# A change to a kernel

A Trainium2 kernel in Tile. Each change is traced through the code before it is run; then its result is given, and at the end why.

## The inputs

From the reference program:

~~~python
D_MODEL = 1024
BATCH = 1
SEQ = 512
DEPTH = 1
ATTN_HEADS = 8
ATTN_HD = 64
ATTN_WIDTH = ATTN_HEADS * ATTN_HD
DILATED_PATTERNS = ((128, 1), (512, 4), (2048, 16))
ATTN_BLOCK = 128
DN_HEADS = 4
DN_KD = 128
DN_VD = 128
DN_QK_WIDTH = DN_HEADS * DN_KD
DN_V_WIDTH = DN_HEADS * DN_VD
DN_CONV_DIM = 2 * DN_QK_WIDTH + DN_V_WIDTH
CONV_K = 4
DN_CHUNK = 64
D_MIX = ATTN_WIDTH + DN_V_WIDTH
IN_SPLITS = (ATTN_WIDTH, 2 * ATTN_WIDTH, 3 * ATTN_WIDTH,
             3 * ATTN_WIDTH + DN_CONV_DIM,
             3 * ATTN_WIDTH + DN_CONV_DIM + DN_V_WIDTH,
             3 * ATTN_WIDTH + DN_CONV_DIM + DN_V_WIDTH + DN_HEADS)
IN_COLS = 3 * ATTN_WIDTH + DN_CONV_DIM + DN_V_WIDTH + 2 * DN_HEADS
N_EXPERTS = 32
TOP_K = 4
D_EXPERT = 1024
SWIGLU_LIMIT = 7.0
SWIGLU_ALPHA = 1.702
MOE_BLOCK = 128
NORM_EPS = 1e-6
kernel_name = 'hybrid_dilated_attn_gdn_moe_adaln'
_drawn_inputs = setup_inputs
def setup_inputs(seed: int = 0) -> dict:
    key = jax.random.key(seed)
    ks = jax.random.split(key, 20)
    D, L, E, F = D_MODEL, DEPTH, N_EXPERTS, D_EXPERT
    nrm = jax.random.normal
    return {
        'x': nrm(ks[0], (BATCH, SEQ, D), jnp.float32),
        'c': nrm(ks[1], (BATCH, D), jnp.float32),
        'w_ada': nrm(ks[2], (L, D, 6 * D), jnp.float32) * (0.5 * D ** -0.5),
        'b_ada': nrm(ks[3], (L, 6 * D), jnp.float32) * 0.02,
        'norm1_w': 1.0 + 0.05 * nrm(ks[4], (L, D), jnp.float32),
        'w_in': nrm(ks[5], (L, D, IN_COLS), jnp.float32) * (D ** -0.5),
        'conv_w': nrm(ks[6], (L, CONV_K, DN_CONV_DIM), jnp.float32) * 0.5,
        'A_log': jnp.log(jax.random.uniform(ks[7], (L, DN_HEADS), jnp.float32, 1.0, 16.0)),
        'dt_bias': jax.random.uniform(ks[8], (L, DN_HEADS), jnp.float32, -4.5, -2.5),
        'dn_norm_w': 1.0 + 0.05 * nrm(ks[9], (L, DN_VD), jnp.float32),
        'w_out': nrm(ks[10], (L, D_MIX, D), jnp.float32) * (D_MIX ** -0.5),
        'norm2_w': 1.0 + 0.05 * nrm(ks[11], (L, D), jnp.float32),
        'w_router': nrm(ks[12], (L, D, E), jnp.float32) * (D ** -0.5),
        'b_router': nrm(ks[13], (L, E), jnp.float32) * 0.01,
        'w1': nrm(ks[14], (L, E, D, 2 * F), jnp.float32) * (D ** -0.5),
        'b1': nrm(ks[15], (L, E, 2 * F), jnp.float32) * 0.01,
        'w2': nrm(ks[16], (L, E, F, D), jnp.float32) * (F ** -0.5),
        'b2': nrm(ks[17], (L, E, D), jnp.float32) * 0.01,
        'final_norm_w': 1.0 + 0.05 * nrm(ks[18], (D,), jnp.float32),
    }
def setup_inputs(seed=0):
    import zlib
    import numpy as np
    out = dict(_drawn_inputs(seed))
    spreads = {}
    factors = {'norm1_w': 3.339,
     'dn_norm_w': 4.469,
     'b_router': 30.47,
     'b1': 64.0,
     'b2': 64.0,
     'norm2_w': 5.017}
    for name, (base, spread) in spreads.items():
        noise = np.random.default_rng([zlib.crc32(name.encode()), seed]).standard_normal(out[name].shape)
        drawn = base * np.exp(spread * noise) if base else spread * noise
        out[name] = __import__('jax').numpy.asarray(drawn.astype(out[name].dtype))
    for name, factor in factors.items():
        out[name] = (out[name] * factor).astype(out[name].dtype)
    return out
~~~

## The kernel

This version passes the check below. Parts that the changes do not touch are left out, as marked.

~~~python
from contextlib import ExitStack, contextmanager
import math
import concourse.bass as bass
import concourse.tile as tile
from concourse import mybir
from concourse._compat import with_exitstack
F32 = mybir.dt.float32
F32R = mybir.dt.float32r
BF16 = mybir.dt.bfloat16
I32 = mybir.dt.int32
U32 = mybir.dt.uint32
AF = mybir.ActivationFunctionType
OP = mybir.AluOpType
AX = mybir.AxisListType
PSUM = bass.MemoryType.PSUM
DRAM = bass.MemoryType.DRAM
P = 128
T = 512
NTB = T // P
D = 1024
KT = D // P
NEG = -1.0e30
EPS = 1e-6
ALPHA = 1.702
GATE_MAX = 7.0 * ALPHA / (1.0 + math.exp(-7.0 * ALPHA))
Z0, DK0, DQ0, DV0 = 3072, 2048, 1536, 2560
ROOM = [128, 128, 64, 64, 96, 64, 64, 192, 32, 96, 32, 160, 64, 64, 128, 64, 128, 64, 96, 64, 96, 64, 96, 32, 96, 64, 96, 64,
        32, 96, 64, 64]
SLOTS = sorted(range(2, 32), key=lambda i: -ROOM[i]) + [0, 1]
ROUNDS = [[(2, o) for o in range(0, r - 63, 64)] + ([(4, r - 32)] if r % 64 else []) for r in ROOM]
COLS, RG = [], []
# ... lines 32 to 35 left out
def tile_block(ctx: ExitStack, tc, x, c, w_ada, b_ada, norm1_w, w_in, conv_w, A_log, dt_bias, dn_norm_w,
               w_out, norm2_w, w_router, b_router, w1, b1, w2, b2, final_norm_w, tab, out):
    nc = tc.nc
    V, S, G, PE = nc.vector, nc.scalar, nc.gpsimd, nc.tensor
    x = x.rearrange("b t d -> (b t) d")
    out = out.rearrange("b t d -> (b t) d")
    w_ada, w_in, w_out = w_ada[0], w_in[0], w_out[0]
    const = ctx.enter_context(tc.tile_pool(name="const", bufs=1))
    dram = ctx.enter_context(tc.tile_pool(name="dram", bufs=1, space=DRAM))
    psx = ctx.enter_context(ExitStack())
    psm = psx.enter_context(tc.tile_pool(name="psm", bufs=1, space=PSUM))
    wp = ctx.enter_context(tc.tile_pool(name="wp", bufs=1, reuse_waits="tile"))
    wx = ctx.enter_context(ExitStack())
    ws = wx.enter_context(tc.tile_pool(name="ws", bufs=1, reuse_waits="tile"))
    mp = wx.enter_context(tc.tile_pool(name="mp", bufs=1))
    hx = ctx.enter_context(ExitStack())
    hp = hx.enter_context(tc.tile_pool(name="hp", bufs=1))
    ex = ctx.enter_context(ExitStack())
    ep = ex.enter_context(tc.tile_pool(name="ep", bufs=1, side="right"))
    def rawtile():
        return wp.tile([P, 2080], F32, name="raw", bufs=2)
    def bank(name, n=4):
        return psm.tile([P, n, 512 // n], F32, name=name, tag="x", bufs=6)
    flat = lambda t: t.rearrange("p a b -> p (a b)")
    def behind(i, name):
        tc.add_manual_dep(i, name, mybir.DependencyInfo(mybir.DependencyClass.NoSync, mybir.DependencyReason.DATA),
                          reason="order")
    @contextmanager
    def in_order(*engines):
        traced = nc.cur_bb.bb.instructions
        seen = {i.name for i in traced}
        yield
        kinds = {e.engine for e in engines}
        before = {}
        for i in nc.cur_bb.bb.instructions:
            if i.name in seen or i.engine not in kinds:
                continue
            if i.engine in before:
                behind(i, before[i.engine])
            before[i.engine] = i.name
    ident = const.tile([P, P], F32, name="ident")
    nc.sync.dma_start(ident, tab[:, 0:P])
    rows = ep.tile([120, P], F32, name="rows")
    S.dma_start(rows[0:8], c.rearrange("o (k p) -> (o k) p", p=P))
    S.dma_start(rows[8:56], b_ada.rearrange("o (k p) -> (o k) p", p=P))
    S.dma_start(rows[56:64], norm1_w.rearrange("o (k p) -> (o k) p", p=P))
    S.dma_start(rows[64:72], norm2_w.rearrange("o (k p) -> (o k) p", p=P))
    S.dma_start(rows[72:120], conv_w.rearrange("o j (k p) -> (o j k) p", p=P))
    xn = ep.tile([P, NTB, D], F32, name="xn")
    for b in range(NTB):
        nc.sync.dma_start(xn[:, b], x[b * P:(b + 1) * P, :])
    ones = const.tile([P, P], F32, name="ones")
    V.memset(ones, 1.0)
    epsc = const.tile([P, 1], F32, name="epsc")
    V.memset(epsc, EPS)
    mhalf = const.tile([P, 16], F32, name="mhalf")
    V.memset(mhalf, -0.5)
    cols = const.tile([P, 120], F32, name="cols")
    cond = const.tile([P, KT], F32, name="cond")
    S.activation(cond, mhalf[:, 0:KT], AF.Silu)
    pt = bank("cols_ps")
    PE.transpose(pt[:, 0, :120], rows, ident[:120, :120])
    V.tensor_copy(cols, pt[:, 0, :120])
    S.activation(cond, cols[:, 0:8], AF.Silu)
    hH = hp.tile([P, KT, T], F32R, name="hH")
    hL = hp.tile([P, KT, T], F32R, name="hL")
    xT = ep.tile([P, KT, T], F32, name="xT")
    st = const.tile([P, 16], F32, name="st")
    for b in range(NTB):
        S.activation(hL[:, 2 * b:2 * b + 2].rearrange("p k t -> p (k t)"), xn[:, b], AF.Square,
                     accum_out=st[:, b:b + 1])
        V.tensor_scalar(st[:, 4 + b:5 + b], st[:, b:b + 1], 1.0 / D, EPS, op0=OP.mult, op1=OP.add)
        G.tensor_tensor(st[:, 12 + b:13 + b], st[:, 4 + b:5 + b], mhalf[:, :1], op=OP.pow)
        V.tensor_scalar(xn[:, b], xn[:, b], st[:, 12 + b:13 + b], None, op0=OP.mult)
        for half in range(2):
            pt = bank("xT_ps")
            for i in range(4):
                k = half * 4 + i
                PE.transpose(pt[:, i], xn[:, b, k * P:(k + 1) * P], ident)
            S.copy(xT[:, half * 4:half * 4 + 4, b * P:(b + 1) * P], pt)
    def split(t, n, eng=V, pool=ws):
        wh = pool.tile([P, 2080], F32R, name="wH", bufs=2 if pool is ws else 1)[:, :n]
        wl = pool.tile([P, 2080], F32R, name="wL", bufs=2 if pool is ws else 1)[:, :n]
        for cs in (slice(0, n // 2), slice(n // 2, n)):
            S.copy(wh[:, cs], t[:, cs])
            eng.tensor_tensor(wl[:, cs], t[:, cs], wh[:, cs].bitcast(F32), op=OP.subtract)
        return wh, wl
    def unit(col, w, eng=V, pool=ws):
        r = rawtile()[:, :KT * w]
        nc.sync.dma_start(r.rearrange("p (k n) -> p k n", k=KT),
                          w_in[:, col:col + w].rearrange("(k p) n -> p k n", p=P))
        wh, wl = split(r, KT * w, eng, pool)
        return wh.rearrange("p (k n) -> p k n", k=KT), wl.rearrange("p (k n) -> p k n", k=KT)
    z1w = unit(Z0 + 260, 260, G, ep)
    mod1 = const.tile([P, 16], F32, name="mod1")
    a1 = const.tile([P, KT], F32, name="a1")
    pz = [bank("z_ps", 1) for b in range(NTB)]
    first = [psm.tile([P, 512], F32, name="mm", bufs=2) for j in range(2)]
    def modulation(k0, n):
        w, m = n * P, 16 // n
        acc = ep.tile([P, 2, w], F32, name="acc", tag="acc2", bufs=2)
        for kk in range(0, KT, m // 2):
            r = ep.tile([P, 2048], F32, name="raw0", bufs=3).rearrange("p (k s n) -> p k s n", s=2, n=w)
            for s in range(2):
                c0 = s * D + k0 * P
                nc.sync.dma_start(r[:, :, s], w_ada[kk * P:(kk + m // 2) * P, c0:c0 + w].rearrange("(k p) n -> p k n", p=P))
            for i in range(m // 2):
                k = kk + i
                if k == 0:
                    V.tensor_scalar(acc, r[:, i], cond[:, 0:1], None, op0=OP.mult)
                else:
                    V.scalar_tensor_tensor(acc, r[:, i], cond[:, k:k + 1], acc, op0=OP.mult, op1=OP.add)
        pm = bank("acc_ps", 1)[:, 0, 0:2 * n].rearrange("p (s i) -> p s i", s=2)
        for s in range(2):
            o = 8 + 8 * s + k0
            PE.matmul(pm[:, s], rows, ident[:120, o:o + n], start=(s == 0), stop=False, skip_group_check=True)
        for s in range(2):
            for i in range(n):
                last = PE.matmul(pm[:, s, i:i + 1], acc[:, s, i * P:(i + 1) * P], ones[:, 0:1], start=False,
                                 stop=(s == 1 and i == n - 1), skip_group_check=True)
        S.copy(mod1.rearrange("p (s k) -> p s k", s=2)[:, :, k0:k0 + n], pm)
        ks = slice(k0, k0 + n)
        if k0 + n == KT:
            V.scalar_tensor_tensor(a1[:, ks], mod1[:, 8 + k0:8 + k0 + n], 1.0, cols[:, 56 + k0:56 + k0 + n],
                                   op0=OP.add, op1=OP.mult)
        else:
            for k in range(k0, k0 + n):
                n1 = cols[:, 56 + k:57 + k]
                S.activation(a1[:, k:k + 1], mod1[:, 8 + k:9 + k], AF.Identity, bias=n1, scale=n1)
        for k in range(k0, k0 + n):
            S.activation(hH[:, k], xT[:, k], AF.Identity, bias=mod1[:, k:k + 1], scale=a1[:, k:k + 1])
            if k0 in (0, KT - n):
                V.tensor_scalar(xT[:, k], xT[:, k], a1[:, k:k + 1], mod1[:, k:k + 1], op0=OP.mult, op1=OP.add)
                V.tensor_tensor(hL[:, k], xT[:, k], hH[:, k].bitcast(F32), op=OP.subtract)
            else:
                S.activation(xT[:, k], xT[:, k], AF.Identity, bias=mod1[:, k:k + 1], scale=a1[:, k:k + 1])
                G.tensor_tensor(hL[:, k], xT[:, k], hH[:, k].bitcast(F32), op=OP.subtract)
        return last.ins
    def z_products(k):
        wh, wl = z1w
        for b in range(NTB):
            bs = slice(b * P, (b + 1) * P)
            PE.matmul(pz[b][:, 0, :260], hH[:, k, bs], wh[:, k], start=(k == 0), stop=False)
            PE.matmul(pz[b][:, 0, :260], hH[:, k, bs], wl[:, k], start=False, stop=False)
        for b in range(NTB):
            PE.matmul(pz[b][:, 0, :260], hL[:, k, b * P:(b + 1) * P], wh[:, k], start=False, stop=(k == KT - 1))
    def k_products(k):
        wh, wl = k0w
        for j in range(2):
            js = slice(j * P, (j + 1) * P)
            PE.matmul(first[j], wl[:, k, js], hH[:, k], start=(k == 0), stop=False)
            PE.matmul(first[j], wh[:, k, js], hH[:, k], start=False, stop=False)
            PE.matmul(first[j], wh[:, k, js], hL[:, k], start=False, stop=(k == KT - 1))
    modulation(0, 2)
    r = rawtile()[:, :2048]
    nc.sync.dma_start(r.rearrange("p (k n) -> p k n", k=KT), w_in[:, DK0:DK0 + 256].rearrange("(k p) n -> p k n", p=P))
    wh, wl = (ws.tile([P, 2080], F32R, name=n, bufs=2)[:, :2048] for n in ("wH", "wL"))
    S.copy(wh, r)
    k0w = [t.rearrange("p (k n) -> p k n", k=KT) for t in (wh, wl)]
    def k_split(k):
        ns = slice(k * 256, k * 256 + 512)
        G.tensor_tensor(wl[:, ns], r[:, ns], wh[:, ns].bitcast(F32), op=OP.subtract)
    for k in range(0, KT, 2):
        k_split(k)
    z_products(0)
    z_products(1)
    for k in (2, 4, 6):
        with tc.issue_after(modulation(k, 2)):
            k_products(k - 2)
            k_products(k - 1)
            z_products(k)
            z_products(k + 1)
    k_products(6)
    k_products(7)
    tabc = const.tile([P, 165], F32, name="tabc")
    nc.sync.dma_start(tabc, tab[:, 1536:1701])
    iotaE, esel, tieb, selF = (tabc[:, i:i + n] for i, n in ((0, 32), (32, 32), (64, 32), (96, 64)))
    pcol, hmask = tabc[:, 160:163], tabc[:, 163:165]
    tabb = ep.tile([P, 3, P], F32, name="tabb", tag="acc2", bufs=2)
    nc.sync.dma_start(tabb, tab[:, 1152:1536].rearrange("p (i n) -> p i n", i=3))
    beforeb = const.tile([P, P], BF16, name="beforeb")
    iotaS = const.tile([P, P], BF16, name="iotaS")
    onesb = const.tile([P, P], BF16, name="onesb")
    sel = const.tile([P, 32], BF16, name="sel")
    for dst, src in ((beforeb, tabb[:, 1]), (iotaS, tabb[:, 2]), (onesb, ones),
                     (sel, selF[:, 0:32])):
        G.tensor_copy(dst, src)
    ab = const.tile([P, 8], F32, name="ab")
    S.dma_start(ab[:, 0:4], A_log.to_broadcast([P, 4]))
    S.dma_start(ab[:, 4:8], dt_bias.to_broadcast([P, 4]))
    wr = const.tile([P, KT, 32], F32, name="wr")
    nc.sync.dma_start(wr, w_router[0].rearrange("(k p) e -> p k e", p=P))
    br = const.tile([P, 32], F32, name="br")
    S.dma_start(br, b_router.to_broadcast([P, 32]))
    ex.close()
    dx_ = ctx.enter_context(ExitStack())
    dn = dx_.enter_context(tc.tile_pool(name="dn", bufs=1, side="right", reuse_waits="tile"))
    tabm = dn.tile([P, 1024], F32, name="tabm")
    G.dma_start(tabm, tab[:, 128:1152])
    negm = dn.tile([P, P], BF16, name="negm")
    identb = dn.tile([P, P], BF16, name="identb")
    negf = dn.tile([P, P], F32, name="dnw")
    G.dma_start(negf, tab[:, 1152:1280])
    G.tensor_copy(negm, negf)
    G.tensor_copy(identb, ident)
    tri, after = tabm[:, 0:P], tabm[:, P:2 * P]
    bmask = tabm[:, 256:512].rearrange("p (i n) -> p i n", i=2)
    nab = tabm[:, 512:1024]
    def tw(name):
        return dn.tile([P, 4, P], F32, name=name, tag="tw", bufs=11)
    def by_channel(wu, j):
        wh, wl = wu
        ps = psm.tile([P, 512], F32, name="mm", bufs=2)
        js = slice(j * P, (j + 1) * P)
        for k in range(KT):
            PE.matmul(ps, wh[:, k, js], hH[:, k], start=(k == 0), stop=False)
            PE.matmul(ps, wh[:, k, js], hL[:, k], start=False, stop=False)
            PE.matmul(ps, wl[:, k, js], hH[:, k], start=False, stop=(k == KT - 1))
        return ps
    def by_token(wu, b, w):
        wh, wl = wu
        ps = psm.tile([P, 512], F32, name="mm", bufs=2)
        bs = slice(b * P, (b + 1) * P)
        for k in range(KT):
            PE.matmul(ps[:, :w], hH[:, k, bs], wh[:, k], start=(k == 0), stop=False)
            PE.matmul(ps[:, :w], hL[:, k, bs], wh[:, k], start=False, stop=False)
            PE.matmul(ps[:, :w], hH[:, k, bs], wl[:, k], start=False, stop=(k == KT - 1))
        return ps[:, :w]
    zs = dn.tile([P, NTB, 512], F32, name="zs")
    ba = const.tile([P, NTB, 8], F32, name="ba")
# ... lines 266 to 268 left out
    def conv(ps, ct, dst):
        w = lambda j: cols[:, 72 + 12 * j + ct:73 + 12 * j + ct]
        t, u = flat(tw("cv")), flat(tw("cu"))
        S.activation(t, ps, AF.Copy, scale=w(3))
        S.copy(u, ps)
        for j in range(3):
            d = 3 - j
            V.scalar_tensor_tensor(t[:, d:], u[:, :T - d], w(j), t[:, d:], op0=OP.mult, op1=OP.add)
        S.activation(dst, t, AF.Silu)
    vtok = dn.tile([P, NTB, 4, P], F32, name="vtok")
    ktok = dn.tile([P, NTB, 4, P], F32, name="ktok")
    qT = dn.tile([P, 4, T], F32, name="qT")
    kT = mp.tile([P, 4, T], F32, name="kT", tag="kX")
    sn = const.tile([P, 3, 8, NTB], F32, name="sn")
    def l2norm(pt, i, scale, dst):
        jk = tw("jk")
        for b in range(NTB):
            S.activation(jk[:, b], pt[:, b], AF.Square, accum_out=sn[:, 0, i, b:b + 1])
        V.tensor_scalar(sn[:, 1, i], sn[:, 0, i], EPS, scale, op0=OP.add, op1=OP.mult)
        G.tensor_tensor(sn[:, 2, i], sn[:, 1, i], mhalf[:, :NTB], op=OP.pow)
        V.tensor_tensor(dst, pt, sn[:, 2, i, :, None].to_broadcast([P, NTB, P]), op=OP.mult)
    macc = []
    def macc_pair(g):
        for half in range(2):
            t = flat(tw("macc"))
            V.memset(t, 0.0)
            nc.sync.dma_start(t[0:1, :], b_ada[:, (2 + g) * D + half * 512:(2 + g) * D + half * 512 + 512])
            macc.append(t)
    def mod_stream():
        macc_pair(0)
        for g in range(4):
            for kk in range(4):
                r = rawtile()[:, :2048].rearrange("p (k n) -> p k n", k=2)
                nc.sync.dma_start(r, w_ada[2 * kk * P:2 * (kk + 1) * P,
                                           (2 + g) * D:(3 + g) * D].rearrange("(k p) n -> p k n", p=P))
                for i in range(2):
                    k = 2 * kk + i
                    for half in range(2):
                        t = macc[2 * g + half]
                        rs = r[:, i, half * 512:half * 512 + 512]
                        if g == kk == 0 and half:
                            G.tensor_tensor(rs, rs, cond[:, k:k + 1].to_broadcast([P, 512]), op=OP.mult)
                            G.tensor_tensor(t, t, rs, op=OP.add)
                        else:
                            V.scalar_tensor_tensor(t, rs, cond[:, k:k + 1], t, op0=OP.mult, op1=OP.add)
                if kk == 2 and g < 3:
                    macc_pair(g + 1)
                yield
# ... lines 317 to 322 left out
    def take(n):
        ahead_.extend(unit(*c_, eng=V if nu[0] else G) for c_ in [next(cols_, None)] if c_)
        nu[0] += 1
        for _ in range(n):
            next(mods, None)
        return ahead_.pop(0)
# ... lines 329 to 361 left out
    dnw = dn.tile([P, P], F32, name="dnw")
    nc.sync.dma_start(dnw, dn_norm_w.to_broadcast([P, P]))
    sm = const.tile([P, 6, 16], F32, name="sm")
    beta, gg, beg = sm[:, 0], sm[:, 1], sm[:, 2]
    sp = const.tile([P, 4, 16], F32, name="sp")
# ... lines 367 to 369 left out
    V.tensor_scalar(t0, t0, 1.0, None, op0=OP.add)
# ... lines 371 to 374 left out
    V.tensor_scalar(t3, t2, 1.0, None, op0=OP.add)
# ... lines 376 to 378 left out
    V.tensor_tensor(t2, t2, t3, op=OP.mult)
    V.tensor_tensor(t0, t0, t2, op=OP.subtract)
    V.scalar_tensor_tensor(t1, t1, 0.0, t0, op0=OP.max, op1=OP.add)
# ... lines 382 to 389 left out
    BT = mp.tile([P, 16, P], F32, name="BT")
    IT = dn.tile([P, 16, P], F32, name="IT")
# ... lines 392 to 410 left out
    NB, BS, HC = 4, 32, 16
    da = dram.tile([16, NB, BS, BS], F32, name="da")
    db = dram.tile([16, P], F32, name="db")
    dx = dram.tile([16, NB, BS, BS], F32, name="dx")
    pb = bank("pb")
    PE.transpose(pb[:16, 0], beta, ident)
    X = mp.tile([P, 16, P], F32, name="X", tag="kX")
# ... lines 418 to 421 left out
    blk = dn.tile([P, 2, BS, HC], F32, name="blk", tag="av1")
# ... lines 423 to 444 left out
    for u in range(2):
        for base, dst in ((0, aq), (512, ak)):
            wu = take(2)
            for j in range(2):
                ps = by_channel(wu, j)
                t = dn.tile([P, T], F32, name="aqk", bufs=2) if u == j == 1 else mp.tile([P, T], F32, name="aqk", tag="h", bufs=8)
# ... lines 451 to 456 left out
        av.append(dn.tile([P, NTB, 256], F32, name=f"av{u}"))
# ... lines 458 to 472 left out
    bcp = wx.enter_context(tc.tile_pool(name="bcp", bufs=1, reuse_waits="tile"))
    bc = bcp.tile([P, 3 * D], F32, name="bc")
    gate2 = const.tile([P, D], F32, name="gate2")
# ... lines 476 to 478 left out
    def mods_bc():
        for i, t in enumerate(macc):
            ps = flat(bank("ps"))
            ns = slice(i * 512, i * 512 + 512)
            PE.matmul(ps, ones, t, start=True, stop=True)
            if i // 2 == 2:
                V.scalar_tensor_tensor(bc[:, ns], ps, 1.0, n2b[:, i * 512 - 2 * D:i * 512 - 2 * D + 512],
                                       op0=OP.add, op1=OP.mult)
            else:
                (S.copy if i else V.tensor_copy)(bc[:, ns] if i < 6 else gate2[:, ns.start - 3 * D:ns.stop - 3 * D], ps)
            yield
    wo = []
    def wo_load(u):
        r = rawtile()[:, :2048]
        nc.sync.dma_start(r.rearrange("p (k n) -> p k n", k=KT),
                          w_out[:, u * 256:u * 256 + 256].rearrange("(k p) n -> p k n", p=P))
        return r
    def wo_split(r):
        wo.append([t.rearrange("p (k n) -> p k n", k=KT) for t in split(r, 2048)])
    wo_raw = [wo_load(u) for u in range(2)]
    apx = ctx.enter_context(ExitStack())
    ap = apx.enter_context(tc.tile_pool(name="ap", bufs=1, reuse_waits="tile"))
    st_ = [dn.tile([P, 4, P], F32, name=f"st{i}") for i in range(2)]
    on = vtok
    kd = ap.tile([P, NTB - 1, 4, P], F32, name="kd")
# ... lines 504 to 506 left out
    def delta():
# ... lines 508 to 513 left out
        def finish(ch, o4, r):
            cs = slice(ch * P, (ch + 1) * P)
            V.tensor_tensor(o4, o4, r, op=OP.mult)
            if ch == 0:
                mD.extend(mp.tile([P, 4, T], F32R, name=n, tag=t) for n, t in (("mHd", "BT"), ("mLd", "kX")))
            mHd, mLd = mD
            pt = bank("pt")
            for h in range(4):
                PE.transpose(pt[:, h], o4[:, h], ident)
            V.tensor_copy(mHd[:, :, cs], pt)
            V.tensor_tensor(mLd[:, :, cs], pt, mHd[:, :, cs].bitcast(F32), op=OP.subtract)
# ... lines 525 to 535 left out
            def part(t, odd):
                return t.rearrange("p h (a o s) -> p h a o s", o=2, s=16 << si)[:, :, :, odd]
# ... lines 538 to 623 left out
    def item(p, b, po):
# ... lines 625 to 627 left out
        for hh in range(2):
# ... lines 629 to 631 left out
            pr = ap.tile([P, T], F32, name="pr", bufs=4)
            sc = ap.tile([P, 4], F32, name="sc", bufs=6)
# ... lines 634 to 638 left out
        for hh, (pr, sc) in enumerate(prs):
# ... lines 640 to 646 left out
        for hh in range(2):
# ... lines 648 to 650 left out
            pT = ap.tile([P, 4, P], F32, name="pT", bufs=4)
# ... lines 652 to 658 left out
        if b == NTB - 1:
            mH[p] = mp.tile([P, T], F32R, name="mH", tag="h", bufs=8)
            mL[p] = mp.tile([P, T], F32R, name="mL", tag="h", bufs=8)
            S.copy(mH[p], flat(po))
            V.tensor_tensor(mL[p], flat(po), mH[p].bitcast(F32), op=OP.subtract)
    def attention():
        live = []
        for s in range(19):
            if s < 16:
                if s % 4 == 0:
                    po = bank("po")
                live.append(item(s // 4, s % 4, po))
            for g in reversed(live):
                next(g, None)
            live = live[-3:]
            yield
    def router():
        psb = bank("psb", 1)
        a2c = const.tile([P, KT], F32, name="a2c")
# ... lines 678 to 694 left out
    def merge(*gens):
        n = max(c for _, c in gens)
        got = [0.0] * len(gens)
        for s in range(n):
            for i, (g, c) in enumerate(gens):
                got[i] += c / n
                while got[i] >= 1.0 - 1e-9:
                    got[i] -= 1.0
                    next(g, None)
        for g, _ in gens:
            for _ in g:
                pass
# ... lines 707 to 709 left out
    late = ctx.enter_context(tc.tile_pool(name="late", bufs=1, side="right", reuse_waits="tile"))
    op_ = wx.enter_context(tc.tile_pool(name="op", bufs=1, reuse_waits="tile"))
    E, HB, NR = 32, 64, 6
    NL, NM = 6, 7
    seq = [0]
    def rawx():
        s = seq[0] % (2 + NL + NM)
        seq[0] += 1
        if NL <= s < NL + 2:
            return rawtile()[:, :2048]
        pool, n = (late, NL) if s < NL else (moe, NM)
        return pool.tile([P, 2048], F32, name="raw", bufs=n)
    W = {}
    def load(which, e, src, upto=8, after=None):
        ts = W.setdefault((which, e), [])
        for i in range(len(ts), min(upto, 8 if which == 1 else 4)):
            t = rawx()
            if after is not None:
                G.tensor_copy(t[0:1, 0:1], after)
            if which == 1:
                nc.sync.dma_start(t, src[i * P:(i + 1) * P, :])
            else:
                nc.sync.dma_start(t.rearrange("p (k n) -> p k n", k=2),
                                  src[2 * i * P:2 * (i + 1) * P, :].rearrange("(k p) n -> p k n", p=P))
            ts.append(t)
    x1 = [op_.tile([P, D], F32, name=f"x1_{b}") for b in range(NTB)]
    for b in range(NTB):
        nc.sync.dma_start(x1[b], x[b * P:(b + 1) * P, :])
    h2d = dram.tile([T, D], F32, name="h2d")
    yd = dram.tile([T, D], F32, name="yd")
    lg = late.tile([P, NTB, E], F32, name="lg")
    s2 = late.tile([P, NTB, 8], F32, name="s2")
    mx8 = late.tile([P, NTB, 8], F32, name="mx8")
    ix8 = late.tile([P, NTB, 8], U32, name="ix8")
    ge = late.tile([P, NTB, 4], F32, name="ge")
    ixf = late.tile([P, NTB, 4], F32, name="ixf")
    o4 = late.tile([P, 2, NTB, 4, E], F32, name="o4", tag="o4")
    oh4, og4 = o4[:, 0], o4[:, 1]
    mkb = late.tile([P, 2, NTB, E], BF16, name="mkb")
    gt = late.tile([P, 2, NTB, E], F32, name="gt")
    by_e = lambda t: t.rearrange("p k e -> p e k")
    b1s = late.tile([P, 2048], BF16, name="b1s")
    b2s = late.tile([P, 1024], F32R, name="b2s")
    for i in range(4):
        f, ns = (oh4, og4)[i % 2].rearrange("p b k e -> p (b k e)"), slice(i * 512, i * 512 + 512)
# ... lines 755 to 760 left out
        q = op_.tile([P, 512], BF16, name="junk")
# ... lines 762 to 764 left out
    for i in range(2):
        f, ns = flat(op_.tile([P, 4, P], F32, name="hT", bufs=2)), slice(i * 512, i * 512 + 512)
# ... lines 767 to 771 left out
    plg = psm.tile([P, NTB, E], F32, name="plg", tag="x", bufs=6)
    def proj(u, b):
        bs = slice(b * P, b * P + P)
        cs = slice(u * 256, u * 256 + 256)
        wh, wl = wo[u]
        ps = psm.tile([P, 512], F32, name="mm", bufs=2)[:, :256]
        for k in range(8):
            PE.matmul(ps, mH[k][:, bs], wh[:, k], start=(k == 0), stop=False)
            PE.matmul(ps, mH[k][:, bs], wl[:, k], start=False, stop=False)
            PE.matmul(ps, mL[k][:, bs], wh[:, k], start=False, stop=(k == 7))
        t = op_.tile([P, 256], F32, name="gm", bufs=2)
        V.tensor_tensor(t, ps, gate1[:, cs], op=OP.mult)
        V.tensor_tensor(x1[b][:, cs], x1[b][:, cs], t, op=OP.add)
    def route_half(b, half, between=lambda: None):
        xh = x1[b][:, half * 512:half * 512 + 512]
        S.activation(op_.tile([P, 512], BF16, name="junk"), xh, AF.Square, accum_out=s2[:, b, half:half + 1])
        pt = bank("pt")
        for i in range(4):
            PE.transpose(pt[:, i], xh[:, i * P:(i + 1) * P], ident)
        hT = op_.tile([P, 4, P], F32, name="hT", bufs=2)
        (S.copy if half else V.tensor_copy)(hT, pt)
        between()
        for i in range(4):
            PE.matmul(plg[:, b], hT[:, i], wr[:, half * 4 + i], start=(b == 0 and half == 0 and i == 0),
                      stop=(b == NTB - 1 and half == 1 and i == 3), skip_group_check=True)
    def gates_of(b):
        V.tensor_scalar(ge[:, b], mx8[:, b, 0:4], mx8[:, b, 0:1], None, op0=OP.subtract)
        S.activation(ge[:, b], ge[:, b], AF.Exp, accum_out=s2[:, b, 2:3])
        V.reciprocal(s2[:, b, 3:4], s2[:, b, 2:3])
        V.tensor_scalar(ge[:, b], ge[:, b], s2[:, b, 3:4], 1.0 / ALPHA, op0=OP.mult, op1=OP.mult)
        V.tensor_tensor(og4[:, b], oh4[:, b], ge[:, b, :, None].to_broadcast([P, 4, E]), op=OP.mult)
        V.tensor_reduce(out=gt[:, 0, b], in_=by_e(og4[:, b]), axis=AX.X, op=OP.add)
    XA, stored = {}, []
    def scaled(b, c0, c1):
        if c0 == 0:
            XA[b] = op_.tile([P, D], F32, name="xa", bufs=4)
        G.tensor_tensor(XA[b][:, c0:c1], x1[b][:, c0:c1], a2[:, c0:c1], op=OP.mult)
    def top4(b, between=lambda: None):
        route_half(b, 1, between)
        V.tensor_tensor(s2[:, b, 4:5], s2[:, b, 0:1], s2[:, b, 1:2], op=OP.add)
# ... lines 812 to 817 left out
        V.max(out=mx8[:, b], in_=lg[:, b])
        V.max_index(out=ix8[:, b], in_max=mx8[:, b], in_values=lg[:, b])
# ... lines 820 to 824 left out
    def store(b):
        x1b, xa = x1[b], XA[b]
        V.scalar_tensor_tensor(xa, xa, s2[:, b, 6:7], shift2, op0=OP.mult, op1=OP.add)
        Q = nc.sync if b >= 2 else S
        w = Q.dma_start(h2d[b * P:(b + 1) * P, :], xa)
        with tc.issue_after(w.ins):
            stored.append(Q.dma_start(yd[b * P:(b + 1) * P, :], x1b).ins)
    def prefetch(n):
        load(1, 0, w1[0, 0], n)
        if n > 8:
            load(1, 1, w1[0, 1], n - 8)
    xacc = []
    pos0 = late.tile([P, NTB, 2], F32, name="pos0")
    def place(dst, mk, pp):
        V.scalar_tensor_tensor(dst, mk, -1024.0, pp, op0=OP.mult, op1=OP.add)
        V.tensor_scalar(dst, dst, 1024.0, None, op0=OP.add)
    OH = {}
    def first_place(b):
        pp = bank("pp", 1)[:, 0, 0:2]
        for a in range(b + 1):
            PE.matmul(pp, beforeb if a == b else onesb, mkb[:, 0, a, 0:2], start=(a == 0), stop=(a == b))
        place(pos0[:, b], mkb[:, 0, b, 0:2], pp)
        OH[b] = op_.tile([P, P], F32, name="oh0", bufs=4)
        V.tensor_scalar(OH[b], iotaS, pos0[:, b, 0:1], None, op0=OP.is_equal)
    def first_rows(b):
        if b == 0:
            xacc.extend(psm.tile([P, 512], F32, name="mm", bufs=2).rearrange("p (k s) -> p k s", k=4) for _ in range(2))
        for k in range(KT):
            PE.matmul(xacc[k // 4][:, k % 4], XA[b][:, k * P:(k + 1) * P], OH[b], start=(b == 0 and k % 4 == 0),
                      stop=(b == NTB - 1 and k % 4 == 3), skip_group_check=True)
# ... lines 855 to 875 left out
    rec0 = late.tile([P, NTB, 2, 6], BF16, name="rec0")
    def init_rec(r):
        n = r.shape[2]
        G.tensor_copy(r[:, :, :, 0], pcol[:, 0:1, None].to_broadcast([P, NTB, n]))
        for b in range(NTB):
            G.memset(r[:, b, :, 1], float(b - NTB))
        G.memset(r[:, :, :, 2], 1.0)
# ... lines 883 to 900 left out
    moe = ctx.enter_context(tc.tile_pool(name="moe", bufs=1, reuse_waits="tile"))
    tabs = moe.tile([P, 64], F32, name="tabs")
# ... lines 903 to 907 left out
    x0 = moe.tile([P, KT, P], F32, name="x0")
# ... lines 909 to 911 left out
    XT = {c: (x0, 1, o) for c, (_, o) in zip(COLS[0], ROUNDS[0])}
    psx.close()
    ps2 = ctx.enter_context(tc.tile_pool(name="ps2", bufs=1, space=PSUM, reuse_waits="tile"))
    AL = []
    def accumulator():
        AL.append(ps2.tile([P, 512], F32, name="acc", bufs=6))
        return AL[-1]
    def accumulators(rounds, bsel):
        accs = []
        for g, _ in rounds:
            ac = [accumulator() for _ in range(2 if g == 2 else 1)]
            w, r = D // g, P // g
            for j, a in enumerate(ac):
                for n in range(g):
                    b = b1s[:96].rearrange("p (a c) -> p a c", a=2)[:, j:j + 3 - len(ac), n * w:n * w + w]
                    PE.matmul(a[n * r:n * r + r].rearrange("p (a c) -> p a c", c=w), bsel(r), b, start=True, stop=False,
                              skip_group_check=True)
            accs.append(ac)
        return accs
    def sel_of(i):
        t = sel if i < 2 else selp
        return lambda r: t[:96, i:i + 1].to_broadcast([96, r])
    ACC = [accumulators(ROUNDS[0], sel_of(0))]
    idx = late.tile([P, len(RG)], U32, name="idx")
    gate = late.tile([P, len(RG)], F32, name="gate")
    part = {2: hmask[:, 1:2], 4: selF[:, 32:33]}
    gate2s, iotas = {}, {}
    for g, w in ((2, 512), (4, 256)):
        r = P // g
        gate2s[g] = moe.tile([P, w], F32, name=f"gate2_{g}")
        iotas[g] = moe.tile([P, g, r], BF16, name=f"iota{g}")
# ... lines 943 to 945 left out
    def positions(i):
        pp = ps2.tile([P, NTB, E], F32, name="tr", bufs=2)
        for b in range(NTB):
            for a in range(b + 1):
                PE.matmul(pp[:, b], beforeb if a == b else onesb, mkb[:, i, a], start=(a == 0), stop=(a == b))
        return pp
    def gate_parts(r, g):
        for i in range(3):
            V.tensor_copy(r[..., 3 + i], g)
            if i < 2:
                V.tensor_tensor(g, g, r[..., 3 + i], op=OP.subtract)
    def fill_lists(rounds, pos_of, rec_of, ix, go, gates=None):
        n = len(rounds)
        ohs, sl = {}, moe.tile([P, n, 6], F32, name="sl", tag="sl", bufs=2)
        for c0, c1 in ((0, 3), (3, 6)) if gates else ((0, 6),):
            if c0:
                gates()
            pl = ps2.tile([P, n, 6], F32, name="tr", bufs=2)
            for i, (g, o) in enumerate(rounds):
                if c0 == 0:
                    oh = ohs[i] = moe.tile([P, NTB, P], BF16, name="oh", bufs=4)
# ... lines 967 to 974 left out
            if c0 == 0:
                f = moe.tile([P, 2, n], F32, name="slf", tag="slf", bufs=2)
# ... lines 977 to 981 left out
        V.tensor_reduce(out=go, in_=sl[:, :, 3:6], axis=AX.X, op=OP.add)
    flat3 = lambda t: t.rearrange("p a b -> p (a b)")
    g0 = late.tile([P, NTB, 2], F32, name="g0")
    def first_gates():
        gates_of(NTB - 2)
        gates_of(NTB - 1)
        V.tensor_copy(g0, gt[:, 0, :, 0:2])
        gate_parts(rec0, g0)
# ... lines 990 to 994 left out
    rec = moe.tile([P, NTB, E, 6], BF16, name="rec")
    oe_ = moe.tile([P, 8 * E], F32, name="order").rearrange("p (i e) -> p i e", e=E)
    ev = moe.tile([P, 2, NR, E], F32, name="ev")
    NX = 4
    xg = [moe.tile([P, 512], F32, name=f"xg{i}") for i in range(NX)]
# ... lines 1000 to 1002 left out
    def transposed(src, name, g):
        m = 8 // g
        xs = moe.tile([P, 4, P], F32, name=name + "S", bufs=3)
        pt = ps2.tile([P, 4, P], F32, name="tr", bufs=2)
        for j in range(m):
            tc.keep_in_program_order(PE.transpose(pt[:, j], src[:, j * P:(j + 1) * P], ident))
        S.copy(xs[:, :m], pt[:, :m])
        return xs, g, 0
    XG, UT, AT = {}, {}, {}
    def gather(key, g, ix, t):
        t = t[:, :D // g]
        G.indirect_dma_start(out=t, out_offset=None, in_=h2d.rearrange("t (h d) -> (t h) d", h=g),
                             in_offset=bass.IndirectOffsetOnAxis(ap=ix, axis=0), bounds_check=g * T - 1, oob_is_err=False)
        XG[key] = t
    def of_channels(x, k, r):
        xs, g, o = x
        m = 8 // g
        return xs[:, k, o:o + r] if g == 1 else xs[:, k % m, k // m * r:k // m * r + r]
    def up(keys, rounds, tiles, bsel):
# ... lines 1022 to 1032 left out
        for key, (g, _), ac in zip(keys, rounds, accs):
            w = D // g
            gl, li = (ac[0], ac[1]) if g == 2 else (ac[0][:, :w], ac[0][:, w:])
            sg = moe.tile([P, 512], F32, name="sg", bufs=2)[:, :w]
            ut = moe.tile([P, 512], F32, name="ut", bufs=3)[:, :w]
# ... lines 1038 to 1041 left out
    def down(keys, rounds, tiles, ix, go, between=lambda i: None, last=False, first=False):
# ... lines 1043 to 1055 left out
        for q, ((g, _), py) in enumerate(zip(rounds, accs)):
# ... lines 1057 to 1060 left out
            y = moe.tile([P, 512], F32, name="y", tag="y", bufs=3)[:, :w]
# ... lines 1062 to 1065 left out
    RES = {}
    def residual():
        for name, pool in (("res", moe), ("out", late)):
            ts = [pool.tile([P, 2048], F32, name="raw", bufs=NM if pool is moe else NL) for _ in range(2)]
            RES[name] = [ts[b // 2][:, b % 2 * D:b % 2 * D + D] for b in range(NTB)]
        for b in range(NTB):
            nc.sync.dma_start(RES["res"][b], yd[b * P:(b + 1) * P, :])
        RES["p2"] = [accumulator() for _ in range(2)]
        for n in range(2):
            bias2(RES["p2"][n], 1, n)
    def gates_by_expert():
        g4 = late.tile([P, 2048], F32, name="raw", bufs=NL)[:, :NTB * 3 * E].rearrange("p (b a e) -> p b a e", b=NTB, a=3)
        for b in range(NTB):
            G.tensor_copy(g4[:, b], gt[:, 0, b, None, :].to_broadcast([P, 3, E]))
        gT = moe.tile([P, 2048], F32R, name="raw", bufs=NM)[:96, :T]
        pt = flat(ps2.tile([P, 4, P], F32, name="tr", bufs=2))[:96]
        for b in range(NTB):
            PE.transpose(pt[:, b * P:b * P + P], g4[:, b].rearrange("p a e -> p (a e)"), ident)
        S.copy(gT, pt)
        V.tensor_tensor(gT[64:], pt[64:], gT[64:].bitcast(F32), op=OP.subtract)
        RES["g"] = gT
    def bias2(pn, b, n):
        PE.matmul(pn, RES["g"][:, b * P:b * P + P], b2s[:96, n * 512:n * 512 + 512], start=True, stop=False)
    def add_rows(py, gcol, ix, first):
        ixb = moe.tile([P, 1 + NTB], F32, name="ixb")
        V.tensor_copy(ixb[:, NTB:], ix)
        V.tensor_scalar(ixb[:, NTB:], ixb[:, NTB:], part[2], 0.5, op0=OP.subtract, op1=OP.mult)
        one = moe.tile([P, NTB, P], F32R, name="one")
# ... lines 1094 to 1096 left out
        y = moe.tile([P, D], F32, name="ylast", tag="big")
        yh, yl = (moe.tile([P, 512], F32R, name=n, tag="y", bufs=3) for n in ("yh", "yl"))
# ... lines 1099 to 1101 left out
        of = lambda t, n: t[n * HB:n * HB + HB]
# ... lines 1103 to 1106 left out
        acc = [[flat(ps2.tile([P, 4, P], F32, name="tr", bufs=2)) for _ in range(2)], RES["p2"][:2], others[:2], others[2:]]
        fx = moe.tile([P, 3, 2 * NTB], F32, name="fx")
# ... lines 1109 to 1115 left out
        def rms(b, xs):
            n = len(xs)
            sq, ms, sc = (fx[:, i, 2 * b:2 * b + n] for i in range(3))
            for i, x in enumerate(xs):
                S.activation(y[:, :D // n], x, AF.Square, accum_out=sq[:, i:i + 1])
                S.activation(ms[:, i:i + 1], sq[:, i:i + 1], AF.Identity, scale=1.0 / D, bias=ms[:, 0:1] if i else epsc)
            G.tensor_tensor(sc[:, 0:1], ms[:, n - 1:n], mhalf[:, :1], op=OP.pow)
# ... lines 1123 to 1147 left out
    pc = ps2.tile([P, E], F32, name="tr", bufs=2)
# ... lines 1149 to 1151 left out
    cmp = moe.tile([P, E, E], F32, name="cmp", tag="big")
    row, col = lambda t: t[:, None, :].to_broadcast([P, E, E]), lambda t: t[:, :, None].to_broadcast([P, E, E])
    V.tensor_tensor(cw, pc, tieb, op=OP.add)
    V.tensor_tensor(cmp, row(cw), col(cw), op=OP.is_gt)
    V.tensor_reduce(out=t, in_=cmp, axis=AX.X, op=OP.add)
    V.tensor_tensor(cmp, row(iotaE), col(t), op=OP.is_equal)
    V.tensor_tensor(cmp, cmp, row(slots), op=OP.mult)
    V.tensor_reduce(out=r, in_=cmp, axis=AX.X, op=OP.add)
    pe = late.tile([P, 1], F32, name="pe")
    V.scalar_tensor_tensor(t, esel, 1.0, r, op0=OP.mult, op1=OP.mult, accum_out=pe)
    selq = late.tile([P, E], F32, name="selq")
    selp = late.tile([P, E], BF16, name="selp")
    V.tensor_scalar(selq, iotaE, pe, None, op0=OP.is_equal)
    V.tensor_copy(selp, selq)
    pi = ps2.tile([P, E], F32, name="tr", bufs=2)
    PE.matmul(pi, pcol[0:E, 0:1].to_broadcast([E, P]), selq[0:E], start=True, stop=True)
    ei = late.tile([P, E], I32, name="ei")
# ... lines 1169 to 1177 left out
    V.tensor_reduce(out=ix_f, in_=og_f, axis=AX.X, op=OP.add)
# ... lines 1179 to 1181 left out
        V.tensor_reduce(out=mkb[:, 1], in_=by_be(oh4), axis=AX.X, op=OP.add)
    V.tensor_tensor(og_f, oh_f, ge.rearrange("p b k -> p (b k)")[:, :, None].to_broadcast([P, NTB * 4, E]), op=OP.mult)
    V.tensor_reduce(out=gt[:, 1], in_=by_be(og4), axis=AX.X, op=OP.add)
    posm = late.tile([P, NTB, E], F32, name="posm")
    place(posm, mkb[:, 1], positions(1))
    gate_parts(rec, gt[:, 1])
    fnw = late.tile([P, D], F32, name="fnw", tag="o4")
    G.dma_start(fnw, final_norm_w[None, :].to_broadcast([P, D]))
    def make_lists(e0, n):
        c0, c1 = COLS[e0][0], COLS[e0 + n - 1][-1] + 1
        of = [e for e in range(e0, e0 + n) for _ in COLS[e]]
        fill_lists(RG[c0:c1], lambda i, b: posm[:, b, of[i]:of[i] + 1], lambda i, b: rec[:, b, of[i]], idx[:, c0:c1], gate[:, c0:c1])
    regs = {}
    def weights(w, i):
        if i < 2:
            return w[0, i]
        if i not in regs:
            regs[i] = nc.sync.value_load(ei[0:1, i:i + 1], min_val=0, max_val=E - 1)
        return w[0, bass.ds(regs[i], 1)].rearrange("o k n -> (o k) n")
# ... lines 1201 to 1206 left out
    def fetch(i):
        for c in COLS[i]:
            gather(c, RG[c][0], idx[:, c:c + 1], xg[nx[0] % NX])
            pending.insert(0, turn(XT, XG, "x", c))
            nx[0] += 1
    def turn(dst, src, name, c):
        return lambda: dst.update({c: transposed(src.pop(c), name, RG[c][0])})
    for s, (what, i) in enumerate(steps):
# ... lines 1215 to 1243 left out
        if i == 12:
            pc = ps2.tile([P, E], F32, name="tr", bufs=2)
            for b in range(NTB):
                PE.matmul(pc, onesb, mkb[:, 1, b], start=(b == 0), stop=(b == NTB - 1))
            fl = moe.tile([P, NR, E], F32, name="fl")
            over = moe.tile([P, E], F32, name="over")
# ... lines 1250 to 1252 left out
            cu = [moe.tile([P, NR * E], F32, name=f"cu{z}") for z in range(2)]
# ... lines 1254 to 1261 left out
            nov = late.tile([P, 1], I32, name="nov")
# ... lines 1263 to 1265 left out
            cj = late.tile([P, 1], F32, name="cj")
            V.memset(cj, 0.0)
    def round_of(j):
        tmp = moe.tile([P, 1024], F32, name="o_tmp", tag="big")
# ... lines 1270 to 1272 left out
        o = moe.tile([P, 2], F32, name="o_er")
        V.tensor_scalar(eq, flf, j, None, op0=OP.is_equal)
# ... lines 1275 to 1277 left out
        ej = moe.tile([P, 1], I32, name="o_ei")
        V.tensor_copy(ej, o[:, 0:1])
        er = nc.sync.value_load(ej[0:1, 0:1], min_val=0, max_val=E - 1)
        V.tensor_reduce(out=oe, in_=eq.rearrange("p (r e) -> p e r", r=NR), axis=AX.X, op=OP.add)
        V.tensor_tensor(tp, posm, oe[:, None, :].to_broadcast([P, NTB, E]), op=OP.mult)
        V.tensor_reduce(out=pv, in_=tp, axis=AX.X, op=OP.add)
        V.tensor_scalar(pv, pv, o[:, 1:2], 4096.0, op0=OP.subtract, op1=OP.subtract)
        rv = moe.tile([P, NTB, 6], BF16, name="o_rv")
# ... lines 1286 to 1289 left out
        sv = moe.tile([P, 1], BF16, name="o_sv")
        V.tensor_tensor(ts, selq, oe, op=OP.mult)
        with nc.allow_low_precision(reason="zeros and ones"):
            V.tensor_reduce(out=sv, in_=ts, axis=AX.X, op=OP.add)
        ix, go = moe.tile([P, 1], U32, name="o_ix"), moe.tile([P, 1], F32, name="o_go")
        fill_lists([(2, 0)], lambda i, b: pv[:, b:b + 1], lambda i, b: rv[:, b], ix, go)
        of = lambda w: w[0, bass.ds(er, 1)].rearrange("o k n -> (o k) n")
# ... lines 1297 to 1300 left out
        V.tensor_scalar(cj, cj, 1.0, None, op0=OP.add)
# ... lines 1302 to 1323 left out
_INS = ["x", "c", "w_ada", "b_ada", "norm1_w", "w_in", "conv_w", "A_log", "dt_bias", "dn_norm_w", "w_out", "norm2_w",
        "w_router", "b_router", "w1", "b1", "w2", "b2", "final_norm_w"]
def kernel(**inputs):
# ... lines 1327 to 1331 left out
    for name in _INS:
        a = np.ascontiguousarray(inputs[name])
        arrays["in_" + name] = a
        args.append(nc.dram_tensor("in_" + name, a.shape, mybir.dt.from_np(a.dtype), kind="ExternalInput").ap())
    arrays["in_tab"] = tables()
    args.append(nc.dram_tensor("in_tab", arrays["in_tab"].shape, F32, kind="ExternalInput").ap())
    args.append(nc.dram_tensor("out_0", (1, T, D), F32, kind="ExternalOutput").ap())
# ... lines 1339 to 1343 left out
~~~

## The check

Each version is built for the chip and then run in the instruction-level simulator with its race detector on. The run must end, and the outputs must be finite and agree with the reference within bounds. A version can fail by a data race, a semaphore race, a deadlock, NaN or inf, wrong values, a read of memory that it has not written, or a refusal by the build. The simulator fills memory that was never written with NaN and refuses most reads of bytes that still belong to an earlier tile. Tile gives a tile its slot at its first write; tiles of one tag take their slots in the order in which the code first writes them, while other ready work may be reordered; a deadlock over slots is found when the kernel is built.

## Change 1, to the kernel above

~~~diff
--- before.py
+++ after.py
@@ -126,50 +126,38 @@
                           w_in[:, col:col + w].rearrange("(k p) n -> p k n", p=P))
         wh, wl = split(r, KT * w, eng, pool)
         return wh.rearrange("p (k n) -> p k n", k=KT), wl.rearrange("p (k n) -> p k n", k=KT)
-    z1w = unit(Z0 + 260, 260, G, ep)
+    z1w = unit(Z0 + 260, 260, V, ep)
     mod1 = const.tile([P, 16], F32, name="mod1")
     a1 = const.tile([P, KT], F32, name="a1")
     pz = [bank("z_ps", 1) for b in range(NTB)]
     first = [psm.tile([P, 512], F32, name="mm", bufs=2) for j in range(2)]
-    def modulation(k0, n):
-        w, m = n * P, 16 // n
-        acc = ep.tile([P, 2, w], F32, name="acc", tag="acc2", bufs=2)
-        for kk in range(0, KT, m // 2):
-            r = ep.tile([P, 2048], F32, name="raw0", bufs=3).rearrange("p (k s n) -> p k s n", s=2, n=w)
+    def modulation(k0, tiles):
+        pr = bank("row_ps", 1)[:, 0, 0:256]
+        for kk in range(0, KT, 2):
+            r = tiles().rearrange("p (k s n) -> p k s n", s=2, n=512)
             for s in range(2):
                 c0 = s * D + k0 * P
-                nc.sync.dma_start(r[:, :, s], w_ada[kk * P:(kk + m // 2) * P, c0:c0 + w].rearrange("(k p) n -> p k n", p=P))
-            for i in range(m // 2):
-                k = kk + i
-                if k == 0:
-                    V.tensor_scalar(acc, r[:, i], cond[:, 0:1], None, op0=OP.mult)
-                else:
-                    V.scalar_tensor_tensor(acc, r[:, i], cond[:, k:k + 1], acc, op0=OP.mult, op1=OP.add)
-        pm = bank("acc_ps", 1)[:, 0, 0:2 * n].rearrange("p (s i) -> p s i", s=2)
-        for s in range(2):
-            o = 8 + 8 * s + k0
-            PE.matmul(pm[:, s], rows, ident[:120, o:o + n], start=(s == 0), stop=False, skip_group_check=True)
-        for s in range(2):
-            for i in range(n):
-                last = PE.matmul(pm[:, s, i:i + 1], acc[:, s, i * P:(i + 1) * P], ones[:, 0:1], start=False,
-                                 stop=(s == 1 and i == n - 1), skip_group_check=True)
-        S.copy(mod1.rearrange("p (s k) -> p s k", s=2)[:, :, k0:k0 + n], pm)
-        ks = slice(k0, k0 + n)
-        if k0 + n == KT:
-            V.scalar_tensor_tensor(a1[:, ks], mod1[:, 8 + k0:8 + k0 + n], 1.0, cols[:, 56 + k0:56 + k0 + n],
-                                   op0=OP.add, op1=OP.mult)
-        else:
-            for k in range(k0, k0 + n):
-                n1 = cols[:, 56 + k:57 + k]
-                S.activation(a1[:, k:k + 1], mod1[:, 8 + k:9 + k], AF.Identity, bias=n1, scale=n1)
-        for k in range(k0, k0 + n):
+                nc.sync.dma_start(r[:, :, s], w_ada[kk * P:(kk + 2) * P, c0:c0 + 512].rearrange("(k p) n -> p k n", p=P))
+            for i in range(2):
+                for q in range(4):
+                    PE.matmul(pr[q * 32:q * 32 + 32], cond[:, kk + i:kk + i + 1].to_broadcast([P, 32]),
+                              r[:, i, q // 2, q % 2 * 256:q % 2 * 256 + 256], start=(kk + i == 0), stop=(kk + i == KT - 1),
+                              skip_group_check=True)
+        row = ep.tile([P, 256], F32, name="row", bufs=2)
+        S.copy(row, pr)
+        pm = bank("acc_ps", 1)[:, 0, 0:8]
+        for c in range(2):
+            last = PE.matmul(pm[:, c:8:2], row[:, c * P:c * P + P], ident[:, 0:P:32], start=(c == 0), stop=(c == 1),
+                             skip_group_check=True)
+        pm = pm.rearrange("p (s i) -> p s i", s=2)
+        V.tensor_tensor(mod1.rearrange("p (s k) -> p s k", s=2)[:, :, k0:k0 + 4], pm,
+                        cols[:, 8:24].rearrange("p (s k) -> p s k", s=2)[:, :, k0:k0 + 4], op=OP.add)
+        V.scalar_tensor_tensor(a1[:, k0:k0 + 4], mod1[:, 8 + k0:12 + k0], 1.0, cols[:, 56 + k0:60 + k0], op0=OP.add,
+                               op1=OP.mult)
+        for k in range(k0, k0 + 4):
             S.activation(hH[:, k], xT[:, k], AF.Identity, bias=mod1[:, k:k + 1], scale=a1[:, k:k + 1])
-            if k0 in (0, KT - n):
-                V.tensor_scalar(xT[:, k], xT[:, k], a1[:, k:k + 1], mod1[:, k:k + 1], op0=OP.mult, op1=OP.add)
-                V.tensor_tensor(hL[:, k], xT[:, k], hH[:, k].bitcast(F32), op=OP.subtract)
-            else:
-                S.activation(xT[:, k], xT[:, k], AF.Identity, bias=mod1[:, k:k + 1], scale=a1[:, k:k + 1])
-                G.tensor_tensor(hL[:, k], xT[:, k], hH[:, k].bitcast(F32), op=OP.subtract)
+            V.tensor_scalar(xT[:, k], xT[:, k], a1[:, k:k + 1], mod1[:, k:k + 1], op0=OP.mult, op1=OP.add)
+            V.tensor_tensor(hL[:, k], xT[:, k], hH[:, k].bitcast(F32), op=OP.subtract)
         return last.ins
     def z_products(k):
         wh, wl = z1w
@@ -186,7 +174,8 @@
             PE.matmul(first[j], wl[:, k, js], hH[:, k], start=(k == 0), stop=False)
             PE.matmul(first[j], wh[:, k, js], hH[:, k], start=False, stop=False)
             PE.matmul(first[j], wh[:, k, js], hL[:, k], start=False, stop=(k == KT - 1))
-    modulation(0, 2)
+    raw0 = lambda: ep.tile([P, 2048], F32, name="raw0", bufs=3)
+    modulation(0, raw0)
     r = rawtile()[:, :2048]
     nc.sync.dma_start(r.rearrange("p (k n) -> p k n", k=KT), w_in[:, DK0:DK0 + 256].rearrange("(k p) n -> p k n", p=P))
     wh, wl = (ws.tile([P, 2080], F32R, name=n, bufs=2)[:, :2048] for n in ("wH", "wL"))
@@ -194,24 +183,25 @@
     k0w = [t.rearrange("p (k n) -> p k n", k=KT) for t in (wh, wl)]
     def k_split(k):
         ns = slice(k * 256, k * 256 + 512)
-        G.tensor_tensor(wl[:, ns], r[:, ns], wh[:, ns].bitcast(F32), op=OP.subtract)
+        V.tensor_tensor(wl[:, ns], r[:, ns], wh[:, ns].bitcast(F32), op=OP.subtract)
     for k in range(0, KT, 2):
         k_split(k)
-    z_products(0)
-    z_products(1)
-    for k in (2, 4, 6):
-        with tc.issue_after(modulation(k, 2)):
-            k_products(k - 2)
-            k_products(k - 1)
+    for k in range(4):
+        z_products(k)
+    k_products(0)
+    k_products(1)
+    it = iter([raw0, raw0, raw0, lambda: rawtile()[:, :2048]])
+    with tc.issue_after(modulation(4, lambda: next(it)())):
+        k_products(2)
+        k_products(3)
+        for k in range(4, KT):
             z_products(k)
-            z_products(k + 1)
-    k_products(6)
-    k_products(7)
+            k_products(k)
     tabc = const.tile([P, 165], F32, name="tabc")
     nc.sync.dma_start(tabc, tab[:, 1536:1701])
     iotaE, esel, tieb, selF = (tabc[:, i:i + n] for i, n in ((0, 32), (32, 32), (64, 32), (96, 64)))
     pcol, hmask = tabc[:, 160:163], tabc[:, 163:165]
-    tabb = ep.tile([P, 3, P], F32, name="tabb", tag="acc2", bufs=2)
+    tabb = ep.tile([P, 3, P], F32, name="tabb")
     nc.sync.dma_start(tabb, tab[:, 1152:1536].rearrange("p (i n) -> p i n", i=3))
     beforeb = const.tile([P, P], BF16, name="beforeb")
     iotaS = const.tile([P, P], BF16, name="iotaS")
~~~

### Trace

1. The diff, hunk by hunk.
- Hunk 1a: the `z1w` split subtract moves from G to V (`wH`, `wL` in `ep`).
- Hunk 1b: `modulation(k0, tiles)` now covers 4 k-columns. PSUM tile `row_ps` (tag "x", `[:, 0, 0:256]`) is accumulated by 32 matmuls in four 32-partition slices. New SBUF tile `row` [128,256], bufs=2. `acc_ps` is written by two strided matmuls. The bias is added on V from `cols[:, 8:24]`. `a1` and `hL` are all on V. Tag `acc2` goes.
- Hunk 2: `raw0` lambda (bufs=3), `modulation(0, raw0)`.
- Hunk 3: `k_split` moves to V; the products are reordered; the last load of `modulation(4, ...)` uses a `raw` slot of `wp`; `tabb` gets its own tag.

2. Loads. `r` is [128,2048] viewed as `p k s n`, s=2, n=512, so k=2. The DMA target `r[:, :, s]` is [128,2,512]; the source is 256 rows by 512 columns as `p k n`, also [128,2,512]. For k0=0: c0=0 (shift columns 0..511), c0=1024 (scale columns 1024..1535). For k0=4: c0=512 and 1536, ending at 2047. kk runs 0,2,4,6, so rows 0..1023 are all loaded. Each s half is filled before the matmuls that read it.

3. Row matmuls: do the shapes agree? The stationary operand is `cond[:, kk+i:kk+i+1].to_broadcast([P, 32])`, K=128, M=32, fp32, written by `S.activation(cond, cols[:, 0:8], AF.Silu)`. The moving operand is [128,256], the output `pr[q*32:q*32+32]` is [32,256] fp32, 1 KiB, inside one bank. Output starts are partitions 0, 32, 64, 96. The Trainium skill, "TensorE: Matmul & The Clock Gate", gives these four as the legal tile positions, with the output's start partition as the column tile; it also carries an XBUS note that quadrant 3 has an unsupported case. The printed kernel already writes `a[n * r:n * r + r]` with g=4, r=32, n=3, i.e. partition 96, from a stationary `t[:96, i:i+1].to_broadcast([96, r])`; `ROOM` holds 96 and 32, so such rounds exist. That case is bf16. An fp32 broadcast stationary is printed as `pcol[0:E, 0:1].to_broadcast([E, P])`. The combination fp32 broadcast, 32 columns, partition 96 is new; the Trainium skill states no rule on it. This stays a residual build risk.

4. Four groups in one bank: does one `start` destroy another's sum? At kk+i=0 all four q have start=True. The Trainium skill, "PSUM — Partial Sum Buffer", says a first matmul clears the written-bits over the bank only on the 32-partition quadrants it writes, and groups in different quadrants are independent. q=0..3 write quadrants 0..3 exactly. Trip k=0: each quadrant cleared and overwritten. Trip k=3: bits set, accumulate. Trip k=7: accumulate, stop. All four use rows 0..127, one row tile, so the row-tile collision case does not arise. Result: quadrant q, column n holds sum over k,p of cond·w_ada at column s·1024 + k0·128 + (q%2)·256 + n, with s=q//2, repeated on 32 partitions. All 128×256 values are written before `S.copy(row, pr)`, so `row` holds no NaN.

5. Turning rows to columns. `PE.matmul(pm[:, c:8:2], row[:, c*P:c*P+P], ident[:, 0:P:32], ...)`: the moving operand is 4 columns (0,32,64,96), so out[m,j] = row[32j, c·128+m], stored at column c+2j. For j=0,c=1: column 1, s=0, offset 128+m, i=1. For j=1,c=0: column 2, s=0, offset 256+m, i=2. For j=3,c=1: column 7, s=1, offset 384+m, i=3. In general column 2j+c = 4s + 2(j%2)+c, which matches `"p (s i) -> p s i", s=2`. The mapping is right.

6. c=1 has start=False on columns 1,3,5,7: does it add onto stale data? c=0 with start=True and M=128 clears the bits of the whole bank on four quadrants and sets them only on the addressed columns 0,2,4,6, since a strided output sets only its own columns. Matmuls complete in program order on TensorE. c=1 finds clear bits and overwrites. The order of c=0 before c=1 matters: the columns are disjoint but the bank is the same tile, the tile's first write is c=0, and Tile keeps two TensorE writers of one bank in queue order. The output is fp32, so the step of 2 elements is 4-byte aligned and costs only speed.

7. Bias and scale. `rows[8:56]` holds `b_ada` tiles 0..47, so `cols[:, 8:16]` is shift bias and `cols[:, 16:24]` scale bias, matching s=0,1. One PSUM input only. `a1 = (mod1[8+k] + 1) * cols[56+k]`, norm1 columns 56..59 then 60..63. `hH` is written from unmodified `xT` on S, V then overwrites `xT[:, k]`; Tile orders that read before the write. `hL[:, k]` earlier held junk squares and is rewritten for k=0..3 and 4..7.

8. PSUM tag "x", 6 slots, in order of first write. `cols_ps` and eight `xT_ps` release after their copies. modulation(0): `row_ps`, `acc_ps`. Then `z_products(0)` first writes four `pz`, held to the end. modulation(4): `row_ps` is the fifth live tile, and `acc_ps`, whose first write waits for `S.copy(row, pr)`, is the fifth after it, once modulation(0)'s two are released by `S.copy(row, pr)` and the `mod1` add, neither of which waits on later work. Peak 4+1 = 5, within the 6 slots. With `mm` at 2 banks the 6 slots make a total of 8. No cycle forms.

9. SBUF slots. `raw0` has 3 slots for 7 tiles; each releases after its 8 matmuls, which wait only on `cond`, the DMA and the `row_ps` bank. `raw` has 2 slots: the z1w raw tile (released after the split), the k0 tile `r` (released after `S.copy(wh, r)` and four `k_split`), then the kk=6 tile of modulation(4), which takes the first slot. `it` supplies four callables for four `tiles()` calls. `[:, :2048]` of a 2080-wide tile rearranges within each partition row.

10. `issue_after(last.ins)`: `k_products(2..7)` and `z_products(4..7)` queue behind modulation(4)'s last matmul. That matmul depends on `row`, not on any product, so the edge is acyclic. `pz` gets k=0..7 once each, start at 0, stop at 7; `first` gets 0,1,2,3,4..7 likewise. Each reads `hH`/`hL` of a k already traced as written.

11. Space in `ep`. Removed: `acc2`, 2×2048 bytes. Added: `row` 2×1024 and `tabb` 1536, 3584 bytes. Net 512 bytes less. `tabb` is filled by its DMA before the G copies. The readers of `pz` and `first` are in lines left out; their operands are unchanged.

12. Precision. Sums stay fp32, accumulated over 8 matmuls; the selection through `ident` multiplies by 1 and 0 on finite values. Engine moves G to V touch SBUF operands starting at partition 0 and compute the same subtraction.

13. Weighing. No traced step reaches a fault: indices, bits, slots and space all close. The riskiest new access is `PE.matmul(pm[:, c:8:2], ..., start=(c == 0))`, closed by the c=0 start clearing the bank's bits so that c=1 overwrites; next is the four-quadrant accumulation, closed by `pr[q * 32:q * 32 + 32]` with `start=(kk + i == 0)`. A build refusal of the fp32 column-tiled or strided-output matmul is possible but not shown. The version is expected to pass.

Verdict before the run: it passes the check (chance of passing: 77 in 100).

### Result

The version passed the check. It also gave the right result on a Trainium2 chip.

## Why change 1 passed

A near version failed with a data race:

~~~text
PsumBankConflict: PSUM bank conflict (core 0): PE WRITE(acc_ps_235) and the earlier PE WRITE(acc_ps_235) both use PSUM bank 3, partitions 0-31, and nothing orders them: the earlier instruction is PE instruction #67 and engine PE is only synchronized with PE instructions through #65. PSUM collision: two Tensor Engine matmuls from different row tiles (stationary operands at SBUF partitions 0 and 32, tiling mode 32x128) write the same PSUM bank quadrant (partitions 0-127 and 0-127) without ordering. The PE array runs different row tiles of one tiling mode concurrently; on trn2 this is NRT error 1004 (PSUM_COLLISION) at 4 or more fp32 columns per matmul and silently wrong sums at 1-2 columns.
[cut]
~~~

From that version to this one:

~~~diff
--- before.py
+++ after.py
@@ -146,10 +146,9 @@
         row = ep.tile([P, 256], F32, name="row", bufs=2)
         S.copy(row, pr)
-        pm = bank("acc_ps", 1)[:, 0, 0:8].rearrange("p (s i) -> p s i", s=2)
-        for j in range(8):
-            q, c = j // 2, j % 2
-            qs = slice(q * 32, q * 32 + 1)
-            last = PE.matmul(pm[:, q // 2, q % 2 * 2 + c:q % 2 * 2 + c + 1], row[qs, c * P:c * P + P], ones[qs, 0:1],
-                             start=(j == 0), stop=(j == 7), skip_group_check=True)
+        pm = bank("acc_ps", 1)[:, 0, 0:8]
+        for c in range(2):
+            last = PE.matmul(pm[:, c:8:2], row[:, c * P:c * P + P], ident[:, 0:P:32], start=(c == 0), stop=(c == 1),
+                             skip_group_check=True)
+        pm = pm.rearrange("p (s i) -> p s i", s=2)
         V.tensor_tensor(mod1.rearrange("p (s k) -> p s k", s=2)[:, :, k0:k0 + 4], pm,
                         cols[:, 8:24].rearrange("p (s k) -> p s k", s=2)[:, :, k0:k0 + 4], op=OP.add)
~~~

The fragile place is the step that turns `row` into columns in the `acc_ps` bank, where several TensorE writes share one bank on all 128 partitions. The deciding rule stands in the message and in the Trainium skill, "PSUM — Partial Sum Buffer": matmuls from different row tiles of one tiling mode may not write the same bank quadrant without ordering, because they run concurrently.

The near version broke it. Its eight matmuls took `row[qs, c * P:c * P + P]` with `qs = slice(q * 32, q * 32 + 1)`, so the stationary operand started at partition 0, 0, 32, 32, 64, 64, 96, 96. The message names stationary operands at partitions 0 and 32 writing `acc_ps_235`: #67, likely j=1, against a later matmul, likely j=2.

This version uses `row[:, c * P:c * P + P]` with `ident[:, 0:P:32]`. Both matmuls contract over partitions 0..127, one row tile, so queue order suffices, and `ident` picks partitions 0, 32, 64, 96 instead of a slice. `start=(c == 0)` clears the bank's bits, so c=1 overwrites columns 1, 3, 5, 7.

The 32 `row_ps` matmuls also share a bank, but they read all 128 partitions and differ only in output quadrant. The passing kernel's `pm` matmuls all started at partition 0.

The trace in hindsight. Steps 4 and 6 decided it: step 4 tested the row-tile case for `row_ps`, step 6 closed the written-bits of `acc_ps`. Step 6 relied on queue order without stating that both `acc_ps` matmuls use one row tile, the condition the near version broke; its operands `row[:, c * P:c * P + P]` and `ident[:, 0:P:32]` meet it. The result settles the doubts of steps 3 and 13: the fp32 32-column matmul into partition 96 and the strided output built and gave right values on the chip. Step 3 leaned on `accumulators`, whose callers for those rounds, and `RG`, are partly left out; step 11 left the readers of `pz` and `first` to left-out lines.

To carry over. When a change has several matmuls of one tiling mode write one PSUM bank on overlapping partitions, list the start partition of each matmul's SBUF operands: slices starting at 0, 32, 64, 96 are different row tiles and are not ordered by the queue, while operands spanning all 128 partitions are one row tile.
